# A change to a kernel

A Trainium2 kernel in raw Bass. Each change is traced through the code before it is run; then its result is given, and at the end why.

## The inputs

From the reference program:

~~~python
D_MODEL = 1024
BATCH = 1
SEQ = 256
DEPTH = 2
D_CONV_A = 512
CONV_A_WIDTH = 3
D_CONV_B = 512
CONV_B_WIDTH = 31
N_HEADS = 16
HEAD_DIM = 64
D_ATTN = N_HEADS * HEAD_DIM
BLOCK_Q = 128
N_GROUPS = 4
EXPERTS_PER_GROUP = 8
N_EXPERTS = N_GROUPS * EXPERTS_PER_GROUP
TOP_K = 2
D_EXPERT = 512
ROW_CHUNK = 256
LN_EPS = 1e-5
DEEPNORM_ALPHA = (2 * DEPTH) ** 0.25
DEEPNORM_BETA = (8 * DEPTH) ** -0.25
N_EVEN = (DEPTH + 1) // 2
N_ODD = DEPTH // 2
D_IN_EVEN = 3 * D_CONV_A + 2 * D_CONV_B
D_MIX_EVEN = D_CONV_A + D_CONV_B
RMS_EPS = 1e-6
ROPE_THETA = 500000.0
SSD_HEAD_DIM = 64
SSD_D_INNER = D_MODEL
SSD_HEADS = SSD_D_INNER // SSD_HEAD_DIM
SSD_GROUPS = 4
SSD_D_STATE = 128
SSD_CONV = 4
SSD_CHUNK = 256
SSD_CONV_DIM = SSD_D_INNER + 2 * SSD_GROUPS * SSD_D_STATE
DIL_PAIRS = ((128, 1), (512, 4), (2048, 16))
DIL_HEAD_DIM = 64
DIL_HEADS_PER_GROUP = 8
DIL_HEADS = DIL_HEADS_PER_GROUP * len(DIL_PAIRS)
DIL_QKV = DIL_HEADS * DIL_HEAD_DIM
MOBA_HEAD_DIM = 64
def setup_inputs(seed=0):
    out = dict(first_inputs(seed))
    for name, value in second_inputs(seed + 1).items():
        if name != "x":
            out[name + "_2"] = value
    return out
def setup_inputs(seed=0):
    import zlib
    import numpy as np
    out = dict(_drawn_inputs(seed))
    spreads = {}
    factors = {'even_conv_b_bias': 3.97,
     'even_norm_b_b': 7.411,
     'router_group_b': 8.0,
     'router_expert_b': 6.291,
     'even_conv_b_2': 6.188,
     'even_q_norm_2': 8.0,
     'even_k_norm_2': 8.0,
     'odd_norm_w_2': 5.751,
     'odd_q_norm_2': 8.0,
     'odd_k_norm_2': 8.0}
    for name, (base, spread) in spreads.items():
        noise = np.random.default_rng([zlib.crc32(name.encode()), seed]).standard_normal(out[name].shape)
        drawn = base * np.exp(spread * noise) if base else spread * noise
        out[name] = jnp.asarray(drawn.astype(out[name].dtype))
    for name, factor in factors.items():
        out[name] = (out[name] * factor).astype(out[name].dtype)
    return out
~~~

## The kernel

This version passes the check below. Parts that the changes do not touch are left out, as marked.

~~~python
from contextlib import ExitStack
import numpy as np
import concourse.bass as bass
from concourse import mybir
F32 = mybir.dt.float32
I32 = mybir.dt.int32
ALU = mybir.AluOpType
ACT = mybir.ActivationFunctionType
AX = mybir.AxisListType.X
P = 128
TOK = 256
D = 1024
KT = D // P
ALPHA = 4 ** 0.25
LN_EPS, RMS_EPS = 1e-5, 1e-6
# ... lines 16 to 42 left out
CONV, MOE0, STICK, MOE1, SSD, MOBA = range(6)
# ... lines 44 to 53 left out
CONST, CONST_WORDS = layout([
# ... lines 55 to 101 left out
def build(nc, a, out, first=0, last=5):
    on = range(first, last + 1)
# ... lines 104 to 114 left out
    with ctx:
# ... lines 116 to 118 left out
        def sem(name):
            if name not in sems:
                sems[name] = ctx.enter_context(nc.semaphore(name))
            return sems[name]
        ring = sb("ring", RING * SLOT_WORDS)
        con = sb("constants_sb", CONST_WORDS)
        par = sb("params_sb", PARAM_WORDS)
        x_w = sb("x_tok", 2 * D)
# ... lines 127 to 129 left out
        arena = sb("arena", ARENA)
        ps = ctx.enter_context(nc.psum_tensor("ps", [P, 8, 512], F32))
        def bank(b):
            return ps[:, b, :]
        def C(name):
            return con[:, CONST[name][0]:CONST[name][1]]
        def Q(name):
            return par[:, PARAM[name][0]:PARAM[name][1]]
# ... lines 138 to 145 left out
        ident, ones = C("ident"), C("ones")
# ... lines 147 to 152 left out
        slot4 = [ring[:, s * SLOT_WORDS:(s + 1) * SLOT_WORDS].rearrange("p (k n) -> p k n", k=4)
                 for s in range(RING)]
        sm = Region(whole=sb("small", 640), size=640)
# ... lines 156 to 161 stand in the diff
        gate = sm(2, "p (t n) -> p t n", t=2)
        g1h = sm(8, "p (t n) -> p t n", t=2)
        tie4 = sm(8, "p (t n) -> p t n", t=2)
        picked = sm(64, "p (t g j) -> p t g j", t=2, g=4)
        el = sm(16, "p (t n) -> p t n", t=2)
        tie8 = sm(16, "p (t n) -> p t n", t=2)
        top = sm(4, "p (n t o) -> p n t o", n=2, t=2)
        one_hot = sm(32, "p (n t j) -> p n t j", n=2, t=2)
        dexp = sm(2, "p (t n) -> p t n", t=2)
        w12 = sm(4, "p (n t o) -> p n t o", n=2, t=2)
        s8 = sm(16, "p (t n) -> p t n", t=2)
        w8 = sm(16, "p (t n) -> p t n", t=2)
        s32 = sm(64, "p (t n) -> p t n", t=2)
        wt32 = sm(64, "p (t n) -> p t n", t=2)
        rankm = sm(72, "p (t n) -> p t n", t=2)
        cnt_f = sm(1)
        ge_m = sm(8, "p (t n) -> p t n", t=2)
        gap, gidx = sm(2), sm(2)
# ... lines 180 to 194 left out
        def wait_x(eng, stage, tiles=(0, 1)):
            for t in tiles:
                if stage == first:
                    eng.wait_ge(x_in, 32)
                else:
                    eng.wait_ge(x_ready[t], stage - first)
# ... lines 201 to 205 left out
            def add(self, ins):
                ins.then_inc(self.sem, 1)
                self.n += 1
# ... lines 209 to 213 left out
            def run(self, ins):
                self.add(ins)
                self.settle()
# ... lines 217 to 258 left out
        dt_v = [ss_s[:, 32 * n:32 * n + 32].rearrange("p (t h) -> p t h", t=2) for n in range(8)]
# ... lines 260 to 279 left out
        at_h = at_qk
# ... lines 281 to 305 left out
        def _(sp):
            sp.dma_start(con[:, 0:P], a["constants"][:, 0:P]).then_inc(x_in, 16)
# ... lines 308 to 365 left out
            def small_loads():
                sp.dma_start(con[:, P:], a["constants"][:, P:]).then_inc(const_in, 16)
# ... lines 368 to 378 left out
            for t in range(2):
                sp.wait_ge(x_ready[t], len(on))
# ... lines 381 to 383 left out
        def _(pool):
            step = Steps(pool, "pool_step")
            def rotate(grp, gains):
                mul = ALU.mult
                for w in range(2):
# ... lines 389 to 407 left out
                    x1, x2 = qk[:, :, :, 0:8], qk[:, :, :, 8:16]
# ... lines 409 to 419 left out
            for n, stage in enumerate(on):
                if stage <= MOE1:
# ... lines 422 to 427 left out
                    for k, v in enumerate((a[f"ln_{kind}_g"], a[f"ln_{kind}_b"])):
                        pool.dma_start(lnr[:, k, :], v[stage // 2:stage // 2 + 1, :]
                                       .broadcast_to([P, D])).then_inc(ln_in, 16)
# ... lines 431 to 435 left out
                if stage == MOBA:
# ... lines 437 to 439 left out
        def _(pe):
            def transposes(name, src, ready=lambda t, kk: None, tiles=(0, 1)):
                for b in range(2 * tiles[0], 2 * tiles[-1] + 2):
                    t, kk = b // 2, b % 2
                    ready(t, kk)
                    for j in range(4):
                        k = 4 * kk + j
                        ins = pe.transpose(bank(b)[:, j * P:(j + 1) * P],
                                           src[:, t, k * P:(k + 1) * P], ident)
                    ins.then_inc(transposed, 1)
            def wait_T(name, n=4):
                pe.wait_ge(moved_T, 4 * turn[name] + n)
            def normed(stage):
                def ready(t, kk):
                    if kk == 0 and stage != first:
                        pe.wait_ge(sem("x_half"), 2 * (stage - first - 1) + t + 1)
                    elif stage != first or kk == 0:
                        wait_x(pe, stage, (t,))
                return ready
            def channels(g, b0):
                arrive(pe, g)
                w = slot8[slot(g)]
                for m in range(4):
                    o = ps[:, b0 + m // 2, (m % 2) * TOK:(m % 2 + 1) * TOK]
                    for k in range(KT):
                        ins = pe.matmul(o, w[:, k, m * P:(m + 1) * P], xT[:, k, :],
                                        start=(k == 0), stop=(k == KT - 1))
                ins.then_inc(chunk_done, 1)
            def tokens(g, b0):
                arrive(pe, g)
                w = slot8[slot(g)]
                for t in range(2):
                    for k in range(KT):
# ... lines 473 to 478 stand in the diff
                        pe.matmul(bank(2 * t + n), scale, x[:, t, n * 512:(n + 1) * 512],
                                  start=True, stop=False, skip_group_check=True)
            def output_tile(g0, n_chunks, mixT, scale, c, t, seeded=False, parts=(0, 1)):
                if c == 0 and scale is not None and not seeded:
                    residual(scale, (t,))
# ... lines 484 to 486 left out
                for n in parts:
                    for k in range(4):
                        ins = pe.matmul(bank(2 * t + n), mixT[:, 4 * c + k, t * P:(t + 1) * P],
                                        w[:, k, n * 512:(n + 1) * 512],
                                        start=(scale is None and c == 0 and k == 0),
                                        stop=(c == n_chunks - 1 and k == 3),
                                        skip_group_check=True)
# ... lines 494 to 497 left out
            def output(g0, n_chunks, mixT, scale, first_chunk=0, before=lambda c, t: None):
                for c in range(first_chunk, n_chunks):
                    for t in range(2):
                        before(c, t)
                        output_tile(g0, n_chunks, mixT, scale, c, t)
            def conv_mixers():
                g = base[CONV]
                transposes("x0", x, lambda t, kk: wait_x(pe, CONV, (t,)))
                wait_T("x0")
                channels(g, 4)
                channels(g + 1, 6)
                pe.wait_ge(const_in, 32)
                pe.wait_ge(sem("cv_sig"), 1)
                channels(g + 2, 4)
                pe.wait_ge(sem("cv_gated"), 1)
                channels(g + 3, 6)
                pe.wait_ge(sem("cv_a_out"), 1)
                channels(g + 4, 4)
# ... lines 516 to 540 left out
            def moe_round(tag, rnd, chunk, arrived, peeled, place):
                def s(name):
                    return sem(f"{tag}_{name}")
                def gather(half, ks=range(4)):
                    for k in ks:
                        for t in range(2):
                            kk = 4 * half + k
# ... lines 548 to 557 left out
                def quad(i, chunk_at):
# ... lines 559 to 563 left out
                    def up(e):
                        if e >= 2:
                            pe.wait_ge(s("hidden_turned"), i * QUAD + (n2 * QUAD + e - 1))
                        for half in range(2):
# ... lines 568 to 572 left out
                            for k in range(4):
                                for q in range(QUAD):
                                    ins = pe.matmul(
# ... lines 576 to 581 left out
                                        skip_group_check=True)
# ... lines 583 to 586 left out
                    def turn_hidden(e):
                        pe.wait_ge(s("hidden"), i * QUAD + (n2 * QUAD + e + 1))
                        pe.transpose(ps[:, 4 + e % 2, 0:P], hid[:, e % 2, :],
                                     ident).then_inc(s("turning"), 1)
# ... lines 591 to 607 left out
                    for k in range(4):
                        arrived(pe, i, 2 * QUAD + k)
                        w = chunk_at(2 * QUAD + k)
                        for part in (range(0, 2), range(2, 4)):
                            if part[0] and k == 3:
                                arrived(pe, i, TAIL)
                            for n in range(2):
                                for e in part:
                                    ins = pe.matmul(ps[e * SLOTS:(e + 1) * SLOTS, 6 + n, :],
# ... lines 617 to 619 left out
                                                    skip_group_check=True)
# ... lines 621 to 635 left out
            def experts(stage, layer):
                no, name = layer_no(stage), f"x{stage}"
# ... lines 638 to 644 left out
                def logits(t):
                    pe.wait_ge(sem("lgT_moved"), 2 * (no - 1) + t + 1)
# ... lines 647 to 660 left out
                for _ in range(FRONT_SPINS):
                    pe.matmul(ps[:, 7, 0:TOK], ident, con[:, 0:TOK], start=True, stop=True,
                              skip_group_check=True)
                pe.wait_ge(sem("chosen"), no)
                pe.matmul(ps[:, 5, 0:32], C("before"), s32[:, 0, :], start=True, stop=True)
                pe.matmul(ps[:, 5, 32:64], ones, s32[:, 0, :], start=True, stop=False)
                pe.matmul(ps[:, 5, 32:64], C("before"), s32[:, 1, :], start=False, stop=True)\
                    .then_inc(sem("ranked"), 1)
                pe.matmul(ps[:, 4, TOK:TOK + 32], ones, s32[:, 0, :], start=True, stop=False)
                pe.matmul(ps[:, 4, TOK:TOK + 32], ones, s32[:, 1, :], start=False, stop=True)\
# ... lines 671 to 692 left out
                with pe.If(n > SLOTS):
# ... lines 694 to 700 left out
                                                + i * (16 * QUAD_CHUNKS) + 16 * (j + RING))
                            moe_round(f"m{layer}_more", rnd, sem(f"m{layer}_more_chunk"), more,
                                      None, lambda j: slot4[j % RING])
# ... lines 704 to 710 stand in the diff
                        pe.wait_ge(sem("sk_taken"), 2 if c == 3 else c)
                        arrive(pe, g + c)
                    w = slot8[slot(g + c)]
# ... lines 714 to 725 left out
                def seed(t):
                    pe.wait_ge(sem("sk_taken"), 6 if t == 0 else 3)
                    for n in range(2):
                        pe.matmul(bank(STICK_OUT[t] + n), C("alpha"),
                                  x[:, t, n * 512:(n + 1) * 512], start=True, stop=False,
                                  skip_group_check=True)
                def out(t, k):
# ... lines 733 to 736 left out
                    for n in range(2):
                        ins = pe.matmul(bank(STICK_OUT[t] + n), sk_mixT[:, k, t * P:(t + 1) * P],
                                        w[:, k % 4, n * 512:(n + 1) * 512], start=False,
                                        stop=(k == KT - 1), skip_group_check=True)
# ... lines 741 to 754 left out
                def later(pr):
# ... lines 756 to 759 left out
                    pe.matmul(o, C("from_on"), m[:, :, 0:TOK], start=True, stop=False,
                              skip_group_check=True)
                    pe.matmul(o[:, :, P:], ones, m[:, :, TOK:], start=False, stop=True,
                              skip_group_check=True)
# ... lines 764 to 768 left out
                def mix(pr):
# ... lines 770 to 774 left out
                    for first_tile in (True, False):
                        for hh in range(2):
# ... lines 777 to 781 left out
                            else:
                                ins = pe.matmul(o[:, P:], sk_v[:, 1, h * 64:(h + 1) * 64],
                                                w[:, TOK:HEAD_COLS], start=False, stop=True,
                                                skip_group_check=True)
# ... lines 786 to 883 left out
            def attention(grp, ahead, extra=None):
# ... lines 885 to 907 left out
                def turn_p(pr):
# ... lines 909 to 912 left out
                    for hh in range(2):
                        for c in range(3):
                            ins = pe.transpose(ps[:, 4 + hh, c * P:(c + 1) * P],
                                               at_p[:, hh, c * P:(c + 1) * P], ident)
                    ins.then_inc(sem("at_turned"), 1)
                def mix(pr):
# ... lines 919 to 923 left out
                    for first_tile in (True, False):
                        for hh in range(2):
                            h, w = 2 * pr + hh, at_pT[:, hh, :]
                            o = ps[64 * hh:64 * hh + 64, b, c:c + TOK]
                            if first_tile:
                                pe.matmul(o, at_v[:, 0, h * 64:(h + 1) * 64], w[:, 0:TOK],
                                          start=True, stop=False, skip_group_check=True)
                            else:
                                ins = pe.matmul(o[:, P:], at_v[:, 1, h * 64:(h + 1) * 64],
                                                w[:, TOK:HEAD_COLS], start=False, stop=True,
                                                skip_group_check=True)
# ... lines 935 to 941 left out
                fill()
                mix(3)
# ... lines 944 to 960 stand in the diff
                pe.matmul(ps[:, 1, 0:16], C("upto"), av[:, 0, :], start=True, stop=True)
                pe.matmul(ps[:, 1, 16:32], ones, av[:, 0, :], start=True, stop=False)
                pe.matmul(ps[:, 1, 16:32], C("upto"), av[:, 1, :], start=False, stop=True)
                sums = con[:, CONST["upto"][0]:CONST["ones"][1]]
                pe.matmul(ps[0:16, 1, 64:64 + TOK], av[:, 0, :], sums, start=True, stop=False,
                          skip_group_check=True)
                pe.matmul(ps[0:16, 1, 64 + P:64 + TOK], av[:, 1, :], C("upto"), start=False,
                          stop=True, skip_group_check=True).then_inc(sem("ss_cs"), 1)
                def turn_x(u):
# ... lines 970 to 972 left out
                    for j in range(4):
                        ins = pe.transpose(bank(2 + u % 2)[:, j * P:(j + 1) * P],
                                           xa[:, 4 * (u % 2) + j, (u // 2) * P:(u // 2 + 1) * P],
                                           ident)
                    ins.then_inc(sem("ss_turned"), 1)
                pe.wait_ge(sem("ss_taken"), 8 * 3)
                channels(g + 4, 4)
                turn_x(0)
                turn_x(1)
                pe.wait_ge(sem("ss_taken"), 8 * 4)
                channels(g + 5, 6)
# ... lines 984 to 1003 left out
                def y(pr):
# ... lines 1005 to 1007 left out
                    for first_tile in (True, False):
                        for hh in range(2):
# ... lines 1010 to 1012 left out
                            if first_tile:
                                pe.matmul(o, ss_x[:, 0, c], m[:, 0:TOK], start=True, stop=False,
                                          skip_group_check=True)
# ... lines 1016 to 1019 left out
                def square_sums(pr):
                    pe.wait_ge(sem("ss_sq"), pr + 1)
                    q = pr // 2
                    pe.matmul(ps[:, 2 + q // 2, (q % 2) * TOK:(q % 2 + 1) * TOK], ones,
# ... lines 1024 to 1055 left out
                weights_T(2, 4)
                output_tile(g + 16, 3, mixT12, None, 1, 1, parts=(1,))
                pe.wait_ge(sem("at_mixT"), 1)
# ... lines 1059 to 1067 stand in the diff
                        half(kind, g + n, part, 4 + 2 * (n % 2))
                no = 1 if SSD in on else 0
                attention(g_no(3), [(kind, g + 4 + n) for n, kind in enumerate("qkv")])
                def first_weights():
                    pe.wait_ge(sem("at_weighed"), no + 1)
                    pe.wait_ge(sem("at_proj"), projected[0])
                    weights_T(0, 0)
                def early():
                    pe.wait_ge(sem("at_mixT"), no + 1)
                    output_tile(g + 8, 2, mixT12, None, 0, 0)
                attention(g_no(4), [("gate", g + 7)], [first_weights, early])
                pe.wait_ge(sem("at_weighed"), no + 2)
# ... lines 1080 to 1082 left out
                pe.wait_ge(sem("at_mixT"), no + 2)
                output(g + 8, 2, mixT12, None, 1)
            if first != CONV:
                pe.wait_ge(const_in, 32)
            run = {CONV: conv_mixers, MOE0: lambda: experts(MOE0, 0), STICK: stick_breaking,
                   MOE1: lambda: experts(MOE1, 1), SSD: ssd_dilated, MOBA: block_attention}
            for stage in on:
                run[stage]()
        @block.scalar
        def _(act):
# ... lines 1093 to 1098 left out
            def move_T(name, dst, scale=1.0, banks=None):
                for b in banks or ((0, 2) if name[0] == "q" else (0, 1)):
                    act.wait_ge(transposed, 4 * turn[name] + b + 1)
                    kk = b % 2
                    act.activation(dst[:, 4 * kk:4 * kk + 4, (b // 2) * P:(b // 2 + 1) * P],
                                   bank(b).rearrange("p (k c) -> p k c", k=4), ACT.Copy,
                                   scale=scale).then_inc(moved_T, 1)
            def done(g):
                act.wait_ge(chunk_done, g + 1)
            def root(n, at=0):
                roots[0] += 1
                act.wait_ge(sem("squares"), roots[0])
                y = root_w[:, TOK + at:TOK + at + n]
                step.run(act.activation(y, root_w[:, at:at + n], ACT.Ln))
                act.activation(y, y, ACT.Exp, scale=-0.5).then_inc(sem("roots"), 1)
            def two_banks(b):
                return ps[:, b:b + 2, :]
            def conv_mixers():
# ... lines 1117 to 1120 left out
                for m in range(4):
                    for k in range(DIAG_TAPS):
                        at = m * CONV_B + VECTOR_TAPS + k
                        act.activation(cv_diag[:, m, k, :], ident, ACT.Copy,
                                       scale=taps[:, at:at + 1]).then_inc(sem("cv_diag"), 1)
# ... lines 1126 to 1135 left out
                for m in range(4):
                    act.activation(cv_mixT[:, 4 + m, :], cv_g[:, m, :], ACT.Silu,
                                   bias=Q("norm_b")[:, m:m + 1], scale=Q("norm_g")[:, m:m + 1])\
# ... lines 1139 to 1143 left out
            def moe_round(tag, rnd, chunk, first_chunk):
                def s(name):
                    return sem(f"{tag}_{name}")
# ... lines 1147 to 1169 left out
            def experts(stage, layer):
# ... lines 1171 to 1181 left out
                act.activation(ge, ge_m, ACT.Exp).then_inc(sem("exp_out"), 1)
                act.wait_ge(sem("exp_arg"), 2 * layer_no(stage))
                act.activation(dexp[:, :, 0], gap, ACT.Exp).then_inc(sem("exp_out"), 1)
# ... lines 1185 to 1196 left out
            def stick_breaking():
# ... lines 1198 to 1212 left out
                def log_part(pr):
                    act.wait_ge(sem("sk_az"), pr + 1)
                    step.run(act.activation(sk_l[:, pr % 2], sk_l[:, pr % 2], ACT.Exp,
                                            scale=-1.0))
# ... lines 1217 to 1269 left out
            def attention(grp, out_g, ahead, between=lambda pr: None):
                move_T(qk_turn(grp), at_qkT, 0.125)
                def exps(pr):
# ... lines 1273 to 1276 left out
                    for hh in range(2):
                        for t in range(2):
                            h = 2 * pr + hh
                            c = slice(0, P) if t == 0 else slice(P, HEAD_COLS)
                            act.activation(at_p[:, hh, c], at_sm[:, hh, c], ACT.Exp,
                                           bias=at_nmx[:, t, h:h + 1],
# ... lines 1283 to 1310 left out
            def spread(grp):
                act.activation(at_wx[grp % 2].rearrange("p t (h d) -> p (t h) d", d=64),
                               at_wt[:, grp].rearrange("p t h -> p (t h)").unsqueeze(2)
                               .broadcast_to([P, 16, 64]), ACT.Copy).then_inc(sem("at_wx"), 1)
            def rms(stage):
                for t in range(2):
# ... lines 1317 to 1333 stand in the diff
                        k = 4 * c + m
                        if c >= 2 and m == 0:
                            act.wait_ge(sem("ss_conv"), 4 * (c - 1))
                        act.activation(ss_pad[:, c % 2, m, 3:3 + TOK], src, ACT.Copy)\
                            .then_inc(sem("ss_taken"), 1)
                        act.activation(xa[:, k, :], src, ACT.Identity, bias=b[:, k:k + 1],
                                       scale=w[:, k, 3:4]).then_inc(sem("ss_taken"), 1)
# ... lines 1341 to 1360 left out
                for n in range(SSD_HEADS // 2):
                    for h in (2 * n, 2 * n + 1):
                        act.wait_ge(sem("ss_arg"), 2 * (h + 1))
                        act.activation(ss_arg[:, h % 2, :], ss_arg[:, h % 2, :], ACT.Exp)\
# ... lines 1365 to 1387 left out
                act.activation(at_em, at_em, ACT.Exp).then_inc(sem("at_em_exp"), 1)
# ... lines 1389 to 1393 left out
            def block_attention():
# ... lines 1395 to 1405 left out
                no = 1 if SSD in on else 0
                def first_spread(pr):
                    if pr == 0:
                        act.wait_ge(sem("at_weighed"), no + 1)
                        spread(0)
                attention(n + 1, 1, [("gate6", g + 7)], first_spread)
                act.wait_ge(sem("at_weighed"), no + 2)
# ... lines 1413 to 1417 left out
            for stage in on:
                run[stage]()
        @block.vector
        def _(dve):
            step = Steps(dve, "dve_step")
# ... lines 1423 to 1426 left out
            def move_T(name, dst, banks=None, column=None):
                if banks is None:
                    banks = (1, 3) if name[0] == "q" else (2, 3)
                for b in banks:
                    kk = b % 2
                    dve.wait_ge(transposed, 4 * turn[name] + b + 1)
                    o = dst[:, 4 * kk:4 * kk + 4, (b // 2) * P:(b // 2 + 1) * P]
# ... lines 1434 to 1436 left out
                    else:
                        f = column[:, 4 * kk:4 * kk + 4].unsqueeze(2).broadcast_to([P, 4, P])
# ... lines 1439 to 1446 left out
            def root_begin(o, i, scale, eps, at=0):
                v, y, w = root_parts(o, at)
                dve.tensor_scalar(v, i, scale, eps, mul, add).then_inc(sem("squares"), 1)
                roots[0] += 1
                return roots[0]
            def root_end(o, n, at=0):
                v, y, w = root_parts(o, at)
                dve.wait_ge(sem("roots"), n)
                step.run(dve.tensor_tensor(w, v, y, mul))
                step.run(dve.tensor_tensor(w, w, y, mul))
                step.run(dve.tensor_scalar(w, w, -0.5, 1.5, mul, add))
# ... lines 1458 to 1464 stand in the diff
                def arrived(t):
                    if stage in (MOE0, MOE1):
                        dve.wait_ge(sem("m_scattered"), 2 * QUADS * layer_no(stage) - 1 + t)
                    elif t == 0:
                        dve.wait_ge(tile_out, out_no(stage))
                    else:
                        dve.wait_ge(chunk_done, base[stage] + STAGE_CHUNKS[stage])
                def statistics(t):
                    for n in range(2):
                        step.add(dve.bn_stats(stats[:, t, n, :], bank(at[t] + n)))
                    step.settle()
                    step.run(dve.bn_aggr(mv[:, t, :], stats[:, t].rearrange("p n s -> p (n s)")))
                    begun[t] = root_begin(rstd[:, t], mv[:, t, 1:2], 1.0, LN_EPS, t)
                def centred(t):
                    dve.wait_ge(ln_in, rows)
                    step.add(dve.scalar_tensor_tensor(
                        x[:, t].rearrange("p (n c) -> p n c", n=2), two_banks(at[t]),
                        mv[:, t, 0:1], lnr[:, 0, :].rearrange("p (n c) -> p n c", n=2),
# ... lines 1483 to 1488 stand in the diff
                                                       lnr[:, 1, n * 512:(n + 1) * 512], mul, add)
                        ins.then_inc(x_ready[t] if n else sem("x_half"), 1)
                arrived(0)
                statistics(0)
                centred(0)
                if stage in (MOE0, MOE1):
                    arrived(1)
                    statistics(1)
                    scaled(0)
                else:
                    scaled(0)
                    arrived(1)
                    statistics(1)
                centred(1)
                scaled(1)
            def taps(src, dst, w, n, which, bias=None):
                for k in which:
                    for m in range(4):
# ... lines 1507 to 1511 left out
                        elif bias is not None:
                            ins = dve.tensor_scalar(dst[:, m, :], src[:, m, 0:TOK],
                                                    w[:, m * n:m * n + 1], bias[:, m:m + 1],
# ... lines 1515 to 1574 left out
            def moe_round(tag, rnd, chunk, first_chunk, choose_first=True):
                def s(name):
                    return sem(f"{tag}_{name}")
# ... lines 1578 to 1603 left out
            def experts(stage, layer):
                no = layer_no(stage)
                dve.memset(rankm[:, :, 32:], 0.0).then_inc(sem("padded"), 1)
                move_T(f"x{stage}", xT, banks=(3,))
                dve.wait_ge(sem("padded"), no)
                dve.wait_ge(sem("logits"), no)
# ... lines 1610 to 1616 left out
                dve.wait_ge(sem("exp_arg"), 2 * no - 1)
# ... lines 1618 to 1630 left out
                def spread(o, i):
                    return dve.tensor_tensor(o.rearrange("p t (g j) -> p t g j", g=4),
                                             g1h.unsqueeze(3).broadcast_to(four),
                                             i.unsqueeze(2).broadcast_to(four), mul)
# ... lines 1635 to 1637 left out
                dve.wait_ge(sem("exp_out"), 2 * no - 1)
                gt = gate[:, :, 0]
                step.run(dve.tensor_reduce(gt, ge, AX, add))
                dve.wait_ge(sem("chosen"), no)
                dve.wait_ge(sem("ranked"), no)
# ... lines 1643 to 1645 left out
                pick_four(slice(0, QUAD)).then_inc(sem("m_picked"), 1)
                dve.wait_ge(sem("exp_out"), 2 * no)
# ... lines 1648 to 1651 left out
                step.run(dve.tensor_tensor(w8, one_hot[:, 0], w12[:, 0].broadcast_to([P, 2, 8]),
                                           mul))
                step.run(dve.tensor_tensor(tie8, one_hot[:, 1], w12[:, 1].broadcast_to([P, 2, 8]),
# ... lines 1655 to 1657 left out
                dve.wait_ge(sem("totalled"), no)
# ... lines 1659 to 1663 left out
                with dve.If(n > SLOTS):
# ... lines 1665 to 1667 left out
                    with dve.Fori(0, ROUNDS - 1) as rnd:
                        with dve.If(n - rnd * SLOTS > SLOTS):
                            dve.wait_ge(sem(f"m{layer}_more_lowered"), rnd + 1)
                            moe_round(f"m{layer}_more", rnd, sem(f"m{layer}_more_chunk"),
                                      rnd * (QUAD_CHUNKS * QUADS) + 1)
                            dve.wait_ge(sem(f"m{layer}_more_scattered"),
# ... lines 1674 to 1680 stand in the diff
                later_mask = C("stick_add").unsqueeze(1).broadcast_to([P, 2, HEAD_COLS])
                def masked(pr):
                    dve.wait_ge(sem("sk_scored"), pr + 1)
# ... lines 1684 to 1716 left out
                for n in range(SB_PAIRS):
                    if n + 1 < SB_PAIRS:
                        masked(n + 1)
                    logs(n)
                    if n + 1 < SB_PAIRS:
# ... lines 1722 to 1732 stand in the diff
                dve.wait_ge(sem("at_sq"), 2 * grp + w + 1)
                if grp:
                    dve.wait_ge(sem("at_qk"), 2 * (grp - 1) + w + 1)
# ... lines 1736 to 1738 left out
                dve.tensor_scalar(head_v[:, w], head_w[:, w], 1.0 / 64, RMS_EPS, mul, add)\
                    .then_inc(sem("head_v"), 1)
            def attention(grp, out_g, mask, qk_ahead, between=lambda pr: None,
                          last=lambda: None):
                move_T(qk_turn(grp), at_qkT)
                def masked(pr):
# ... lines 1745 to 1748 left out
                    dve.tensor_tensor(at_sm, ps[:, 2:4, 0:HEAD_COLS],
                                      mask.unsqueeze(1).broadcast_to([P, 2, HEAD_COLS]), add)\
                        .then_inc(sem("at_masked"), 1)
                    dve.wait_ge(sem("at_masked"), n + 1)
                    hs = slice(2 * pr, 2 * pr + 2)
# ... lines 1754 to 1785 left out
                if qk_ahead:
                    mean_squares(grp + 1, "k")
                last()
# ... lines 1789 to 1812 stand in the diff
                        for j in range(2):
                            step.run(dve.scalar_tensor_tensor(
# ... lines 1815 to 1826 left out
                for u in range(4):
                    t, hs = u // 2, slice(8 * (u % 2), 8 * (u % 2) + 8)
                    dve.wait_ge(sem("ss_turned"), u + 1)
                    dve.tensor_tensor(
# ... lines 1831 to 1833 left out
                        d[6][:, t, hs].unsqueeze(2).broadcast_to(hd), mul).then_inc(sem("ss_x"), 1)
# ... lines 1835 to 1877 left out
                def between(pr):
# ... lines 1879 to 1885 left out
                    else:
                        for m in range(8):
                            q = m // 2
                            step.add(dve.scalar_tensor_tensor(
                                xa[:, m, :], xa[:, m, :], Q("ssd_norm")[:, m:m + 1],
# ... lines 1891 to 1901 left out
                dve.tensor_tensor(em3, mx3, lm.unsqueeze(1).broadcast_to([P, 3, 16]), sub)\
# ... lines 1903 to 1907 left out
                dve.tensor_tensor(wt3, em3, ls.unsqueeze(1).broadcast_to([P, 3, 16]), mul)\
# ... lines 1909 to 1916 left out
                    if q:
                        step.run(dve.tensor_tensor(at_oT[:, 0], at_oT[:, 0], at_oT[:, q], add))
# ... lines 1919 to 1926 stand in the diff
                    else:
# ... lines 1928 to 1937 stand in the diff
                mean_squares(n, "q")
                mean_squares(n, "k")
# ... lines 1940 to 1942 left out
                def mixed(grp):
                    o = at_oT[:, grp].rearrange("p (b k) t -> p b (k t)", b=2)
                    wT = (3 if two else 0) + grp + 1
# ... lines 1946 to 1949 left out
                    dve.wait_ge(sem("at_proj"), (10 if two else 0) + 4 * (grp + 1))
# ... lines 1951 to 1957 left out
                finish(MOBA)
            if first != CONV:
                dve.wait_ge(const_in, 32)
            run = {CONV: conv_mixers, MOE0: lambda: experts(MOE0, 0), STICK: stick_breaking,
                   MOE1: lambda: experts(MOE1, 1), SSD: ssd_dilated, MOBA: block_attention}
            if first != CONV:
                wait_x(dve, first)
            for stage in on:
# ... lines 1966 to 2033 left out
~~~

## The check

Each version is built for the chip and then run in the instruction-level simulator with its race detector on. The run must end, and the outputs must be finite and agree with the reference within bounds. A version can fail by a data race, a semaphore race, a deadlock, NaN or inf, wrong values, a read of memory that it has not written, or a refusal by the build. The simulator fills memory that was never written with NaN and refuses most reads of bytes that still belong to an earlier tile. The race detector takes semaphore waits and drains, with what follows from them, as order. Queue order serves between TensorE's matmuls and transposes, except in the row-tile case below; on another engine it does not order a compute instruction's write after an earlier compute instruction's read, whatever the distance. It also counts as data races, when nothing orders them, two engines on one PSUM bank and 32-partition quadrant, reads included; two matmuls from different row tiles of one tiling mode into one bank and quadrant; and two Pool instructions in which different Q7 cores both read or both write the same 16 partitions, the cores being counted from each operand's start partition. A wait on an engine's compute instruction covers its earlier compute instructions. Most reads of SBUF or PSUM bytes last written under another tensor's name are refused, padding included.

## Change 1, to the kernel above

~~~diff
--- before.py
+++ after.py
@@ -156,6 +156,7 @@
         stats = sm(24, "p (t n s) -> p t n s", t=2, n=2)
         mv = sm(4, "p (t s) -> p t s", t=2)
         rstd = sm(2, "p (t s) -> p t s", t=2)
+        rms_r = sm(2, "p (t s) -> p t s", t=2)
         lg = sm(72, "p (t n) -> p t n", t=2)
         gm = sm(2, "p (t n) -> p t n", t=2)
         ge = sm(8, "p (t n) -> p t n", t=2)
@@ -473,6 +474,10 @@
                         ins = pe.matmul(bank(b0 + t), xT[:, k, t * P:(t + 1) * P], w[:, k, :],
                                         start=(k == 0), stop=(k == KT - 1))
                 ins.then_inc(chunk_done, 1)
+            def keep_warm(n):
+                for _ in range(n):
+                    pe.matmul(ps[:, 5, 0:TOK], ident, con[:, 0:TOK], start=True, stop=True,
+                              skip_group_check=True)
             def residual(scale, tiles=(0, 1)):
                 for t in tiles:
                     for n in range(2):
@@ -704,7 +709,11 @@
                     pe.sem_inc(sem(f"m{layer}_more_over"), 1)
             def stick_breaking():
                 g = base[STICK]
-                transposes("x2", x, normed(STICK))
+                if MOE0 in on:
+                    keep_warm(8)
+                transposes("x2", x, normed(STICK), (0,))
+                keep_warm(2)
+                transposes("x2", x, normed(STICK), (1,))
                 wait_T("x2")
                 def quarter(c, q):
                     if q == 0:
@@ -944,17 +953,23 @@
                 fill()
             def ssd_dilated():
                 g = base[SSD]
-                transposes("h4", at_h, lambda t, kk: pe.wait_ge(sem(f"h_ready{t}"), 1))
+                def ready(t, kk):
+                    pe.wait_ge(sem(f"h_ready{t}"), kk + 1)
+                if MOE1 in on:
+                    keep_warm(17)
+                transposes("h4", at_h, ready, (0,))
+                transposes("h4", at_h, ready, (1,))
                 wait_T("h4")
+                channels(g, 4)
+                channels(g + 1, 6)
                 dw = Q("dt_w").rearrange("p (k n) -> p k n", k=KT)
                 for t in range(2):
                     for k in range(KT):
                         ins = pe.matmul(ps[:, 0, t * 16:(t + 1) * 16], xT[:, k, t * P:(t + 1) * P],
                                         dw[:, k, :], start=(k == 0), stop=(k == KT - 1))
                 ins.then_inc(sem("ss_dt"), 1)
-                for c in range(4):
-                    if c >= 2:
-                        pe.wait_ge(sem("ss_taken"), 8 * (c - 1))
+                for c in (2, 3):
+                    pe.wait_ge(sem("ss_taken"), 8 * (c - 1))
                     channels(g + c, 4 + 2 * (c % 2))
                 pe.wait_ge(sem("ss_a"), 1)
                 av = dt_v[5]
@@ -1059,9 +1074,12 @@
                 output(g + 16, 3, mixT12, None, 2)
             def block_attention():
                 g = base[MOBA]
-                transposes("h5", at_h,
-                           lambda t, kk: pe.wait_ge(sem(f"h_ready{t}"),
-                                                    2 if first <= SSD else 1))
+                def ready(t, kk):
+                    pe.wait_ge(sem(f"h_ready{t}"), (2 if SSD in on else 0) + kk + 1)
+                transposes("h5", at_h, ready, (0,))
+                if SSD in on:
+                    keep_warm(7)
+                transposes("h5", at_h, ready, (1,))
                 wait_T("h5")
                 for n, kind in enumerate(("q", "k", "v", "gate")):
                     for part in range(2):
@@ -1317,17 +1335,20 @@
                     wait_x(act, stage, (t,))
                     act.activation(junk[:, t, :], x[:, t, :], ACT.Square,
                                    accum_out=mv[:, t, 0:1]).then_inc(sem("h_sq"), 1)
-                root(2)
+                    root(1, 2 + t)
             def ssd_dilated():
                 g = base[SSD]
                 rms(SSD)
-                act.wait_ge(sem("ss_dabs"), 1)
-                step.run(act.activation(dt_v[2], dt_v[1], ACT.Exp, scale=-1.0))
-                act.activation(dt_v[3], dt_v[2], ACT.Ln, bias=ones[:, 0:1])\
-                    .then_inc(sem("ss_soft"), 1)
-                act.activation(dt_v[4][:, 0, :], Q("a_log"), ACT.Exp).then_inc(sem("ss_soft"), 1)
+                def soft_dt():
+                    act.wait_ge(sem("ss_dabs"), 1)
+                    step.run(act.activation(dt_v[2], dt_v[1], ACT.Exp, scale=-1.0))
+                    act.activation(dt_v[3], dt_v[2], ACT.Ln, bias=ones[:, 0:1])\
+                        .then_inc(sem("ss_soft"), 1)
+                    act.activation(dt_v[4][:, 0, :], Q("a_log"), ACT.Exp).then_inc(sem("ss_soft"), 1)
                 w, b = Q("conv2_w").rearrange("p (m k) -> p m k", k=4), Q("conv2_b")
                 for c in range(4):
+                    if c == 2:
+                        soft_dt()
                     done(g + c)
                     for m in range(4):
                         src = ps[:, 4 + 2 * (c % 2) + m // 2, (m % 2) * TOK:(m % 2 + 1) * TOK]
@@ -1458,7 +1479,7 @@
                 step.run(dve.tensor_tensor(o, y, w, mul))
             def inv_root(o, i, scale, eps):
                 root_end(o, root_begin(o, i, scale, eps))
-            def layer_norm(stage):
+            def layer_norm(stage, before_last=lambda: None):
                 rows = 32 * (stage - first + 1)
                 begun = {}
                 at = STICK_OUT if stage == STICK else (0, 2)
@@ -1483,6 +1504,8 @@
                         sub, mul))
                 def scaled(t):
                     root_end(rstd[:, t], begun[t], t)
+                    if t:
+                        before_last()
                     for n in range(2):
                         part = x[:, t, n * 512:(n + 1) * 512]
                         ins = dve.scalar_tensor_tensor(part, part, rstd[:, t, 0:1],
@@ -1674,7 +1697,10 @@
                                         rnd * (2 * QUADS) + 2 * QUADS)
                             dve.tensor_scalar(rankm, rankm, -float(SLOTS), None, add)\
                                 .then_inc(sem(f"m{layer}_more_lowered"), 1)
-                layer_norm(stage)
+                if stage == MOE1 and SSD in on:
+                    layer_norm(stage, lambda: rms_begin(1, 0))
+                else:
+                    layer_norm(stage)
             def stick_breaking():
                 g = base[STICK]
                 move_T("x2", xT)
@@ -1722,11 +1748,15 @@
                         magnitude(n + 1)
                         soft(n + 1)
                 layer_norm(STICK)
-            def rms_norm(no):
-                dve.wait_ge(sem("h_sq"), 2 * no)
-                inv_root(rstd[:, :, 0], mv[:, :, 0], 1.0 / D, RMS_EPS)
-                for t in range(2):
-                    dve.tensor_scalar(at_h[:, t], x[:, t], rstd[:, t, 0:1], None, mul)\
+            rms_begun = {}
+            def rms_begin(no, t):
+                dve.wait_ge(sem("h_sq"), 2 * (no - 1) + t + 1)
+                rms_begun[no, t] = root_begin(rms_r[:, t], mv[:, t, 0:1], 1.0 / D, RMS_EPS, 2 + t)
+            def rms_norm(no, t):
+                root_end(rms_r[:, t], rms_begun[no, t], 2 + t)
+                for n in range(2):
+                    c = slice(n * 512, (n + 1) * 512)
+                    dve.tensor_scalar(at_h[:, t, c], x[:, t, c], rms_r[:, t, 0:1], None, mul)\
                         .then_inc(sem(f"h_ready{t}"), 1)
             def mean_squares(grp, kind):
                 w = int(kind == "k")
@@ -1789,24 +1819,31 @@
                 move_o(1)
             def ssd_dilated():
                 g = base[SSD]
-                rms_norm(1)
+                if MOE1 not in on:
+                    rms_begin(1, 0)
+                rms_norm(1, 0)
+                rms_begin(1, 1)
+                rms_norm(1, 1)
                 move_T("h4", xT, range(4), Q("norm4"))
                 pad0 = ss_pad[:, :, :, 0:3].rearrange("p b m t -> p (b m) t")
                 step.add(dve.memset(pad0, 0.0))
                 d = dt_v
-                dve.wait_ge(sem("ss_dt"), 1)
-                step.run(dve.tensor_tensor(
-                    d[0], ps[:, 0, 0:32].rearrange("p (t h) -> p t h", t=2),
-                    Q("dt_b").unsqueeze(1).broadcast_to([P, 2, 16]), add))
-                dve.scalar_tensor_tensor(d[1], d[0], -1.0, d[0], mul, ALU.max)\
-                    .then_inc(sem("ss_dabs"), 1)
-                dve.wait_ge(sem("ss_soft"), 2)
-                step.run(dve.scalar_tensor_tensor(d[6], d[0], 0.0, d[3], ALU.max, add))
-                dve.scalar_tensor_tensor(d[5], d[6], -1.0,
-                                         d[4][:, 0:1, :].broadcast_to([P, 2, 16]), mul, mul)\
-                    .then_inc(sem("ss_a"), 1)
+                def steps():
+                    dve.wait_ge(sem("ss_dt"), 1)
+                    step.run(dve.tensor_tensor(
+                        d[0], ps[:, 0, 0:32].rearrange("p (t h) -> p t h", t=2),
+                        Q("dt_b").unsqueeze(1).broadcast_to([P, 2, 16]), add))
+                    dve.scalar_tensor_tensor(d[1], d[0], -1.0, d[0], mul, ALU.max)\
+                        .then_inc(sem("ss_dabs"), 1)
+                    dve.wait_ge(sem("ss_soft"), 2)
+                    step.run(dve.scalar_tensor_tensor(d[6], d[0], 0.0, d[3], ALU.max, add))
+                    dve.scalar_tensor_tensor(d[5], d[6], -1.0,
+                                             d[4][:, 0:1, :].broadcast_to([P, 2, 16]), mul, mul)\
+                        .then_inc(sem("ss_a"), 1)
                 w = Q("conv2_w")
                 for c in range(4):
+                    if c == 2:
+                        steps()
                     for m in range(4):
                         k = 4 * c + m
                         dve.wait_ge(sem("ss_taken"), 2 * k + 2)
@@ -1919,8 +1956,11 @@
                 dve.wait_ge(sem("at_proj"), 10)
                 dve.tensor_tensor(mixT12[:, 8:12, :], at_oT[:, 0], at_g4, mul)\
                     .then_inc(sem("at_mixT"), 1)
-                finish(SSD)
-            def finish(stage):
+                def normed(t):
+                    rms_begin(2, t)
+                    rms_norm(2, t)
+                finish(SSD, normed if MOBA in on else lambda t: None)
+            def finish(stage, after=lambda t: None):
                 for t in range(2):
                     if t == 0:
                         dve.wait_ge(tile_out, out_no(stage))
@@ -1928,10 +1968,14 @@
                         dve.wait_ge(chunk_done, base[stage] + STAGE_CHUNKS[stage])
                     xt = x[:, t].rearrange("p (n c) -> p n c", n=2)
                     dve.tensor_tensor(xt, two_banks(2 * t), xt, add).then_inc(x_ready[t], 1)
+                    after(t)
             def block_attention():
                 g = base[MOBA]
                 two = SSD in on
-                rms_norm(2 if two else 1)
+                if not two:
+                    for t in range(2):
+                        rms_begin(1, t)
+                        rms_norm(1, t)
                 move_T("h5", xT, range(4), Q("norm5"))
                 causal = C("att_add")[:, 3 * HEAD_COLS:]
                 n, no = g_no(3), (1 if two else 0)
~~~

### Trace

1. The hunks in order.
- `rms_r = sm(2, ...)`: two more words per partition of "small" (640 words).
- `keep_warm(n)`: PE matmuls of `ident` on `con[:, 0:TOK]` into PSUM bank 5, columns 0 to 255, with no semaphore.
- `stick_breaking` (PE): 8 spins, transposes of tile 0, 2 spins, transposes of tile 1.
- `ssd_dilated` (PE): `h_ready{t}` counted per half, 17 spins, transposes split by tile, `channels(g, 4)` and `channels(g + 1, 6)` moved ahead of the `ss_dt` matmuls in bank 0.
- `block_attention` (PE): `h_ready` thresholds, 7 spins.
- ScalarE `rms`: `root(2)` becomes `root(1, 2 + t)` per tile. `soft_dt` moves from before the channel loop to `c == 2`.
- VectorE `layer_norm`: a `before_last` hook; MOE1 passes `rms_begin(1, 0)`.
- VectorE `rms_begin`/`rms_norm`: per tile, two `h_ready` increments per tile.
- VectorE `ssd_dilated`: the dt block becomes `steps()`, called at `c == 2`.
- `finish`: an `after` hook; SSD passes the norm for MOBA. `block_attention` skips the norm when SSD ran.

2. Space and operands. `rms_r` adds 8 bytes per partition in a region of 640 words. The allocations are partly omitted, so no total is formed; the growth is small. The spins read `ident` and `con[:, 0:TOK]`; `con[:, 0:P]` comes with `x_in`, for which PE's first transposes wait (`wait_x` in `conv_mixers`), and for the rest either `conv_mixers` has `pe.wait_ge(const_in, 32)` or the entry does under `if first != CONV`, so the bytes are loaded. The output is 256 fp32 columns, half a bank, which is legal.

3. Do the spins in bank 5 meet another engine? After MoE, LayerNorm reads `bank(at[t] + n)`, with `at` (0, 2): banks 0 to 3. Bank 5 last held `ps[:, 4 + e % 2, 0:P]` for odd e, and the turned hidden values must be read out before PE's down matmuls can use them, so earlier PE work already waited. The moving lines themselves are left out. After SSD, PE waits `at_mixT` before its last output chunk. In the printed lines nothing reads bank 5 then.

4. Transposed tiles and counts. `transposes(..., (0,))` runs b = 0, 1; `(1,)` runs b = 2, 3. `transposed` gets four increments per name, as `4 * turn[name] + b + 1` expects. `h_ready0` gets 1, 2 in SSD and 3, 4 in MOBA; PE waits kk + 1, then 2 + kk + 1. Without SSD, MOBA waits 1, 2. They agree. In MOBA, tile 0 transposes write banks 0 and 1 only after `finish` read `two_banks(0)` and then produced `h_ready0`. Tile 1 follows the same way with banks 2 and 3.

5. Roots. VectorE order at MOE1: squares for LN tile 0, LN tile 1, then `rms_begin(1, 0)` inside `scaled(1)`, then `rms_begin(1, 1)`. ScalarE needs `x_ready[0]` for its first Square; that comes from `scaled(0)`, which is already issued. It then sends `h_sq` 1, so `dve.wait_ge(sem("h_sq"), 1)` ends. The second Square waits `x_ready[1]`, sent by `scaled(1)` before `rms_begin(1, 1)`. `mv[:, t, 0:1]` is overwritten by ScalarE only after `x_ready[t]`, which comes behind `centred(t)` that read it. Offsets 2 and 3 keep the root words apart from LN's 0 and 1. For MOBA, `x_ready[t]` precedes `after(t)` in `finish`, so no cycle forms.

6. Can the moved dt block deadlock? PE: channels g, g+1, then dt, then `ss_taken` 8 and 16 for c = 2, 3, then `ss_a`. ScalarE: c = 0, 1 give `ss_taken` 16 without any dt wait; at c = 2 `soft_dt` waits `ss_dabs`. VectorE: convolves c = 0 and 1 using `ss_taken` 2 to 16, then `steps()` waits `ss_dt`, sends `ss_dabs`, waits `ss_soft` 2, sends `ss_a`. ScalarE c = 2 wants `ss_conv` 4, from VectorE's c = 0. Every wait has a producer that is already reachable. Bank 0's dt write follows `wait_T("h4")`, so VectorE's reads of it are over.

7. Moving a block of VectorE work also moves its waits. Which wait used to stand between the padding memset and its readers? The write is

`pad0 = ss_pad[:, :, :, 0:3]...`
`step.add(dve.memset(pad0, 0.0))`

`Steps.add` only does `ins.then_inc(self.sem, 1)` and `self.n += 1`; waiting is left to `settle`, which `run` calls. Formerly the next `step.run(dve.tensor_tensor(d[0], ...))` settled, covering the memset before any convolution. That `step.run` is now inside `steps()`, called at `c == 2`.

8. Run the new VectorE loop. c = 0: `steps()` is skipped. m = 0, k = 0: `dve.wait_ge(sem("ss_taken"), 2)`, then directly `for j in range(2): step.run(dve.scalar_tensor_tensor(`. The hunk ends at the wait (old line 1812) and this loop is line 1813, so no hidden line lies between. The operands at 1815 on are left out, but ScalarE puts the tokens at `ss_pad[:, c % 2, m, 3:3 + TOK]` and applies tap 3 from `src` with `w[:, k, 3:4]`. The remaining three taps need windows starting at 0, 1 and 2, and each contains padding columns. The first tap's `run` settles only after that tap is issued.

9. Does `ss_taken` 2 imply the memset indirectly? ScalarE's increments need `chunk_done`, which needs PE's `wait_T("h4")`, which needs VectorE's `move_T`. `move_T` comes before the memset on VectorE, so its completion says nothing about the memset. No semaphore that PE or ScalarE waits for there is raised by the memset or a later VectorE instruction. The chain does not cover it.

10. Does the queue cover it? The Trainium skill's VectorE page says the pipeline drain does not make a same-engine read after write safe. Only a sequencer wait separates the two instructions. So the memset write and the first tap's read of `ss_pad` buffer 0, m = 0, columns 0 to 2 are unordered. From the second tap on, `settle` has waited for the memset as well. At c = 1 buffer 1 is therefore covered.

11. Other places. In `finish`, `at_h[:, 0]` is now written while PE may still run tile 1's output from `mixT12`; `at_h = at_qk`, and the arena layout is left out, so aliasing cannot be settled here. In `rms_norm`, `root_end` ends with `step.run`, so `rms_r` is complete before its use as a scalar.

12. Weighing. The memset race is present on every schedule in which SSD runs, since no wait that covers the memset stands between the two instructions. The values would probably come out right in the simulator, but the detector should report the pair. Counts, roots and PSUM banks close. The forecast is a data race on `ss_pad`'s padding columns between the VectorE memset and the first convolution tap.

Verdict before the run: it fails with a data race (chance of passing: 7 in 100).

### Result

The version failed with a data race.

~~~text
RaceCondition: Single-core race (core 0)
READ(arena) without proper synchronization with prior op WRITE(arena) which is DVE instruction #485, but this READ is only synchronized with DVE instructions through #484.
Prior Instruction I-7118 : DVE Memset out=[dt.float32@arena_set+6144:[[15800, 128], [259, 8], [1, 3]]] mode=Const constant=0  update:S[dve_step]++1
Current Instruction I-7120 : DVE TensorScalarPtr wait:S[ss_taken]>=2 out=[dt.float32@arena_set:[[15800, 128], [1, 256]]] in=[dt.float32@arena_set+6144:[[15800, 128], [1, 256]], dt.float32@params_sb_set+924:[[1324, 128], [1, 1]], dt.float32@arena_set:[[15800, 128], [1, 256]]] op0=AluOpType.mult reverse0=False op1=AluOpType.add reverse1=False apply_transpose=False is_tensor_scalar_addr=False is_scalar_tensor_tensor=True is_tensor_tensor_scan=False negate_second_output=False  update:S[dve_step]++1
~~~

## Trying a fix

Steps 7 to 10 found this fault. The prior write, DVE #485, is `step.add(dve.memset(pad0, 0.0))`, with runs of 3 words. The tap waiting `ss_taken` >= 2 is synchronized only through #484. A DVE wait on the memset's own increment, ahead of the channel loop, is required.

~~~diff
--- before.py
+++ after.py
@@ -1827,5 +1827,5 @@
                 move_T("h4", xT, range(4), Q("norm4"))
                 pad0 = ss_pad[:, :, :, 0:3].rearrange("p b m t -> p (b m) t")
-                step.add(dve.memset(pad0, 0.0))
+                step.run(dve.memset(pad0, 0.0))
                 d = dt_v
                 def steps():
~~~

`run` adds the same single increment and settles at once, so every tap starts after the memset has finished. The `dve_step` count is unchanged, and the memset depends on no later producer, so no cycle forms. The moved dt block can stay at `c == 2`. The remaining risk is a second race that this first one hid, such as the early `at_h` writes in `finish` over omitted arena layout; the printed waits suggest none. Chance of passing: 87 in 100.

The patched version passed the check.

The pass confirms that a settle on the memset's own increment is enough order, and that the check finds no second fault behind the first; the patched version was not run on a chip. The try called a wait on the memset's own increment, ahead of the channel loop, required, which is too strict: a drain, or a wait on a later VectorE instruction's increment, would also serve if it stands before the first tap. It cures the fault and adds no order beyond the need: the first tap has to follow the memset anyway. All of the change stays, the dt block at `c == 2` included. The printed lines show no other place to mend.

## Why change 1 failed

The deciding rule is in the message and the Trainium skill's VectorE page: program order and the pipeline drain do not make a same-engine read after write safe.

Before the change, the settle of `step.run(dve.tensor_tensor(d[0], ...))` protected the padding. It stood right after the memset and ahead of every tap.

On a chip the missing order is real, but the tap starts only after PE has done a whole channel chunk and ScalarE its first two activations on it, so the short memset has likely landed. Harm is not run.

The trace in hindsight. The forecast before the run was right, and by the real cause, found in steps 7 to 10.

Steps 3, 7, 8 and 11 leaned on left-out lines: how the hidden values are moved out of bank 5, the body of `settle`, the tap operands, and the arena layout. The message now prints the tap's operands. The doubt in step 11, about `at_h` written while `mixT12` is being read, stays in the patched version, whose only edit is the memset line; the check reported no race there. The patched version also retains the spins in bank 5 and the new root and `h_ready` counts, so those closings held in the simulator.

To carry over. When a block is moved later on one engine, list the writes before it that nothing has yet waited for, and check whether a wait inside the block was what ordered them before the accesses that now come first.
